# A change to a kernel

A Trainium2 kernel in raw Bass. Each change is traced through the code before it is run; then its result is given, and at the end why.

## The inputs

From the reference program:

~~~python
D_MODEL = 1024
BATCH = 1
SEQ = 128
DEPTH = 1
DEC_BATCH = 1
DEC_SEQ = 512
PAST_LEN = 128
GRID_W = 64
M_HEADS = 8
M_DK = 64
M_DV = 128
M_WIDTH = M_HEADS * M_DV
CHUNK = 64
A_HEADS = 16
KV_HEADS = 4
GROUP = A_HEADS // KV_HEADS
HEAD_DIM = 64
A_WIDTH = A_HEADS * HEAD_DIM
ROPE_THETA = 10000.0
Q_BLOCK = 128
D_FF = 2816
N_MOD = 9
EPS = 1e-6
MIX_SIZES = (M_HEADS * M_DK, M_HEADS * M_DK, M_WIDTH, M_WIDTH, 4 * M_HEADS,
             A_WIDTH, KV_HEADS * HEAD_DIM, KV_HEADS * HEAD_DIM, 2 * D_MODEL)
D_PROJ = sum(MIX_SIZES)
kernel_name = "hybrid_mlstm_gqa_flow_step"
_drawn_inputs = setup_inputs
def setup_inputs(seed: int = 0) -> dict:
    key = jax.random.key(seed)
    ks = jax.random.split(key, 24)
    nrm = jax.random.normal
    f_bias_base = jnp.stack([jnp.zeros((M_HEADS,)), jnp.linspace(3.0, 6.0, M_HEADS)])
    return {
        "x_prompt": nrm(ks[0], (BATCH, SEQ, D_MODEL), jnp.float32),
        "x_sample": nrm(ks[1], (DEC_BATCH, DEC_SEQ, D_MODEL), jnp.float32),
        "c": nrm(ks[2], (DEC_BATCH, D_MODEL), jnp.float32),
        "cache_k": nrm(ks[3], (DEC_BATCH, DEPTH, PAST_LEN, KV_HEADS, HEAD_DIM), jnp.float32),
        "cache_v": nrm(ks[4], (DEC_BATCH, DEPTH, PAST_LEN, KV_HEADS, HEAD_DIM), jnp.float32),
        "state_C": 0.5 * nrm(ks[5], (DEC_BATCH, DEPTH, 2, M_HEADS, M_DK, M_DV), jnp.float32),
        "state_n": 0.5 * nrm(ks[6], (DEC_BATCH, DEPTH, 2, M_HEADS, M_DK), jnp.float32),
        "state_m": 0.5 * nrm(ks[7], (DEC_BATCH, DEPTH, 2, M_HEADS), jnp.float32),
        "c_ctx": nrm(ks[8], (D_MODEL,), jnp.float32),
        "w_mod": 0.5 * D_MODEL ** -0.5 * nrm(ks[9], (DEPTH, D_MODEL, N_MOD * D_MODEL), jnp.float32),
        "b_mod": 0.02 * nrm(ks[10], (DEPTH, N_MOD * D_MODEL), jnp.float32),
        "norm_pre": 1.0 + 0.05 * nrm(ks[11], (DEPTH, 3, D_MODEL), jnp.float32),
        "norm_post": 1.0 + 0.05 * nrm(ks[12], (DEPTH, 3, D_MODEL), jnp.float32),
        "ffn_w_in": D_MODEL ** -0.5 * nrm(ks[13], (DEPTH, 2, D_MODEL, 2 * D_FF), jnp.float32),
        "ffn_w_out": D_FF ** -0.5 * nrm(ks[14], (DEPTH, 2, D_FF, D_MODEL), jnp.float32),
        "w_in_mix": D_MODEL ** -0.5 * nrm(ks[15], (DEPTH, D_MODEL, D_PROJ), jnp.float32),
        "mlstm_gate_bias": f_bias_base + 0.1 * nrm(ks[16], (DEPTH, 2, 2, M_HEADS), jnp.float32),
        "mlstm_norm": 1.0 + 0.05 * nrm(ks[17], (DEPTH, M_WIDTH), jnp.float32),
        "qk_norm": 1.0 + 0.05 * nrm(ks[18], (DEPTH, 2, HEAD_DIM), jnp.float32),
        "w_branch_m": M_WIDTH ** -0.5 * nrm(ks[19], (DEPTH, M_WIDTH, D_MODEL), jnp.float32),
        "w_branch_a": A_WIDTH ** -0.5 * nrm(ks[20], (DEPTH, A_WIDTH, D_MODEL), jnp.float32),
        "w_out": D_MODEL ** -0.5 * nrm(ks[21], (DEPTH, D_MODEL, D_MODEL), jnp.float32),
    }
def setup_inputs(seed=0):
    import zlib
    import numpy as np
    out = dict(_drawn_inputs(seed))
    spreads = {}
    factors = {'cache_k': 4.358,
     'cache_v': 3.71,
     'state_C': 4.986,
     'state_n': 8.0,
     'state_m': 8.0,
     'norm_post': 2.973,
     'mlstm_norm': 4.148}
    for name, (base, spread) in spreads.items():
        noise = np.random.default_rng([zlib.crc32(name.encode()), seed]).standard_normal(out[name].shape)
        drawn = base * np.exp(spread * noise) if base else spread * noise
        out[name] = __import__('jax').numpy.asarray(drawn.astype(out[name].dtype))
    for name, factor in factors.items():
        out[name] = (out[name] * factor).astype(out[name].dtype)
    return out
~~~

## The kernel

This version passes the check below. Parts that the changes do not touch are left out, as marked.

~~~python
from contextlib import ExitStack
import numpy as np
import concourse.bass as bass
from concourse import mybir
F32 = mybir.dt.float32
F32R = mybir.dt.float32r
ALU = mybir.AluOpType
ACT = mybir.ActivationFunctionType
AX = mybir.AxisListType
P = 128
D = 1024
KC = D // P
TP, TS = 128, 512
N = TP + TS
LAG = 3
BANK_A = 2
LN_EXP = "natural_log_exp_and_others"
NT = N // P
HALF = N // 2
DFF = 2816
NJ = DFF // P
PHASES = (8, 8, 6)
PAST = 128
H, DK, DV = 8, 64, 128
AH, KVH, HD = 16, 4, 64
GRID_W = 64
EPS = 1e-6
NMOD = 9
MOD_T = 4
MOD_W = MOD_T * P
MOD_FIRST = 2 * KC // MOD_T
MOD_LATER = NMOD * KC // MOD_T - MOD_FIRST
MOD_DVE = 2
MOD_K = ((0, 3), (3, 6), (6, 8))
RAWS = 4
GROUPS = ((0, slice(0, TP)), (1, slice(TP, N)))
L_GATE, L_MQ, L_MK, L_MV, L_AV, L_AK, L_AQ, L_MO, L_BM, L_BA, L_OUT, L_END = np.cumsum(
    [0, 1, 4, 4, 8, 2, 2, 8, 8, 16, 16, 8]).tolist()
FFN_TILES = 2 * NJ + KC * len(PHASES)
T_MIX = FFN_TILES
T_FFN1 = T_MIX + L_END
T_END = T_FFN1 + FFN_TILES
ROW_M, ROW_END = 2 + 2 * NT + 4 + 7, 2 + 2 * NT + 4 + 7 + 4 + 3
QK = L_MO - L_AK
NKC = L_AQ - L_AK
UNITS = NT * 4
HEADS = NT * AH
STATES = ((0, 0), (1, 0), (0, 1), (1, 4), (0, 2), (1, 3), (0, 3), (1, 2))
C_N = 6 * P + 2 * TS
R_N = H * P + 4 * P + P
V_PRE, V_POST, V_MN, V_CC, V_QG, V_KG, V_N = 72, 96, 120, 128, 144, 145, 146
class Tile:
    def __init__(self, c, i=0):
        self.c, self.i = c, i
        self.raw, self.slot = c % RAWS, c % 2
        self.n = 4 * i + c
        self.quad = i + c // 4
        self.pair = 2 * i + c // 2
    def plus(self, k):
        return Tile(self.c + k, self.i)
def build(nc, a):
    ctx = ExitStack()
    with ctx:
        def sem(name):
            return ctx.enter_context(nc.semaphore(name))
        def at(name, shape, dt, offset):
            return nc.alloc_sbuf_tensor_at(name, shape, dt, offset=offset)
        row = N * 4
        cur = [-(-nc.sbuf_base // 64) * 64]
        def place(name, shape, dt=F32):
            t = at(name, shape, dt, cur[0])
            cur[0] += -(-int(np.prod(shape[1:])) * 4 // 32) * 32
            return t
# ... lines 74 to 91 left out
        sa = [place(f"sa{s}", [P, N]) for s in range(2)]
# ... lines 93 to 113 left out
        t1 = at("t1", [H, 2, N], F32, x_at + 15360)
# ... lines 115 to 118 left out
        hm = at("hm", [P, H, N], F32, r1)
        mq = at("mq", [P, 4, N], F32, r2)
        mk = at("mk", [P, 4, N], F32, r2 + 4 * row)
# ... lines 122 to 124 left out
        tk = place("tk", [P, 3, NT, 2, H])
# ... lines 126 to 134 left out
        qw = at("qw", [P, 2, 2, P], F32, sq_at)
        hmt = at("hmt", [P, 2, 2, P], F32, sb_at + 2560)
# ... lines 137 to 150 left out
        assert max(end_m, end_a, r3 + 2 * KC * row, mw_at + (KC + 2) * MOD_W * 4) <= nc.sbuf_usable_end
        ident, ones_d, ones_h, swap = (cst[:, n * P:(n + 1) * P] for n in range(4))
        mask = [cst[:, (4 + d) * P:(5 + d) * P] for d in range(2)]
        cos, sin = cst[:, 6 * P:6 * P + TS], cst[:, 6 * P + TS:6 * P + 2 * TS]
        sel1 = rowc[:, 0:H * P].rearrange("h (g p) -> h g p", g=H)
        sel2 = rowc[:, H * P:H * P + 4 * P].rearrange("h (j p) -> h j p", j=4)
        one_row = rowc[:, H * P + 4 * P:R_N]
        psum = ctx.enter_context(nc.psum_tensor("psum", [P, 8, 512], F32))
        def half_out(slot, h):
            return psum[:, 2 * slot + h, 0:HALF]
        def qk(n):
            return ak[:, n, :] if n < NKC else aq[:, n - NKC, :]
        def both(slot):
            return psum[:, 2 * slot:2 * slot + 2, 0:HALF]
        def flat(slot):
            return psum[:, 2 * slot:2 * slot + 2, :].rearrange("p b n -> p (b n)")
        def halves(t):
            return t.rearrange("p (h n) -> p h n", h=2)
        def mod_out(n, bank=7):
            return psum[:, bank, n:n + P]
        ld_small, ld_row, ld_x = sem("ld_small"), sem("ld_row"), [sem(f"ld_x{c}") for c in range(NT)]
        raw_in = [sem(f"raw_in{s}") for s in range(RAWS)]
        raw_free = sem("raw_free")
        w_hi = sem("w_hi")
        tile_done = sem("tile_done")
        ev = [sem("ev0"), sem("ev1")]
# ... lines 177 to 193 left out
        st_in, kw_in, kv_done, st_upd = sem("st_in"), sem("kw_in"), sem("kv_done"), sem("st_upd")
        front, e_min, e_exp, qw_in, s_in = (sem(n) for n in ("front", "e_min", "e_exp", "qw_in", "s_in"))
        nums, den_s, hm_in, ss_in, hm_sc, hm_t, hm_ev = (
            sem(n) for n in ("nums", "den_s", "hm_in", "ss_in", "hm_sc", "hm_t", "hm_ev"))
# ... lines 198 to 209 left out
        def _(sp):
            def load(t, src, nk=KC):
                sp.wait_ge(raw_free, t.n + 1)
                sp.dma_start(raw[t.raw][:, 0:nk, :].rearrange("p k c -> p (k c)"), src).then_inc(raw_in[t.raw], 16)
            def load_mod(n, part):
                lo, hi = MOD_K[part]
                if not (isinstance(n, int) and n == 0):
                    sp.wait_ge(mod_mul, 2 * (KC * (n - 1) + hi))
                src = pick(a["w_mod"][:, :, lo * MOD_W:hi * MOD_W], MOD_FIRST + n)
                sp.dma_start(mw[:, lo:hi, :].rearrange("p k c -> p (k c)"), src).then_inc(mod_in[part], 16)
            def pick(tiles, n):
                if isinstance(n, int):
                    return tiles[n]
                return tiles[bass.ds(n, 1)].rearrange("o p c -> p (o c)")
# ... lines 224 to 240 left out
                    def ahead(n, u):
                        if u == 0 and not (isinstance(n, int) and n in (0, MOD_LATER - 2)):
                            load_mod(n - 1, 2)
                        elif u >= 2:
                            load_mod(n, u - 2)
                    def load_in(i):
                        for u in range(4):
                            if not (isinstance(i, int) and f == 0 and p == 0 and i == 0):
                                load(Tile(base + u, i), pick(a["w_ffn_in"], f * 2 * NJ + 2 * j0 + 4 * i + u))
                            if f == 0 and p < 2:
                                ahead(it + i, u)
                    def load_out(i):
                        for u in range(4):
                            src = a["w_ffn_out"][:, :, j0 * P:(j0 + nj) * P]
                            load(Tile(base + u, i), pick(src, f * KC + 4 * i + u), nj)
                            if f == 0:
                                ahead(it + i, u)
# ... lines 258 to 279 left out
            def mix(lo, hi):
                for l in range(lo, hi):
                    load(Tile(T_MIX + l), a["w_mix"][l])
# ... lines 283 to 285 left out
            for d in range(2):
# ... lines 287 to 289 left out
                sp.dma_start(cs[:, d, c, :, DV:DV + 1],
                             a["state_n"][0, 0, d].rearrange("(j g) (k o) -> (g k) j o", g=2, o=1),
                             allow_slow_non_contiguous=True).then_inc(st_in, 16)
            mix(RAWS, L_AV + 2)
            sp.wait_ge(row_d, ROW_M)
            sp.dma_start(a["o_m"].rearrange("a b d h -> h (a b d)"), mout[:, :],
                         allow_slow_non_contiguous=True).then_inc(misc_st, 16)
            sp.wait_ge(st_upd, 2)
            for d in range(2):
                sp.dma_start(a["o_C"][0, 0, d].rearrange("(j g) k v -> (g k) j v", g=2),
                             cp[:, d, :, 0:DV]).then_inc(misc_st, 16)
                sp.dma_start(a["o_n"][0, 0, d].rearrange("(j g) (k o) -> (g k) j o", g=2, o=1),
                             cp[:, d, :, DV:DV + 1], allow_slow_non_contiguous=True).then_inc(misc_st, 16)
            sp.wait_ge(hm_ev, UNITS)
            sp.wait_ge(misc_st, 16 * 5)
            for r in range(2):
# ... lines 306 to 309 left out
            for hh in range(2):
                sp.dma_start(ak[hh * HD:(hh + 1) * HD, NKC:2 * NKC, :], ak[(1 - hh) * HD:(2 - hh) * HD, 0:NKC, :]).then_inc(ak_sw, 16)
            mix(L_AQ + 6, L_MO + 2)
            sp.wait_ge(ck_ev, 2)
# ... lines 314 to 329 left out
        def _(pe):
            mm, tp = pe.matmul, pe.transpose
            def project(t, nk, hi, lo, ready=None, first=0):
# ... lines 333 to 343 left out
                last.then_inc(tile_done, 1)
            def project_two(t0, t1, ready, first):
                for t in (t0, t1):
                    pe.wait_ge(raw_free, t.n + 1 + RAWS)
# ... lines 348 to 362 left out
            def modulate(s):
                pe.wait_ge(mod0_in[s], 16)
                for t in range(MOD_T):
                    out = mod_out(2 * (MOD_T * s + t)).rearrange("p (o g) -> p o g", g=2)
                    for k in range(KC):
                        both_c = silc[:, :, k].rearrange("p (o g) -> p o g", o=1).broadcast_to([P, P // 2, 2])
                        last = mm(out, mw0[s][:, k, t * P:(t + 1) * P], both_c, start=(k == 0), stop=(k == KC - 1))
                return last
            def sum_mod(n):
                pe.wait_ge(mod_mul, 2 * KC * (n + 1))
                pe.wait_ge(mod_ev, n + 1)
                sum_products(7).then_inc(mod_done, 1)
            def sum_products(bank):
                for t in range(MOD_T):
                    for g in range(2):
                        last = mm(mod_out(2 * t + g, bank), macc[:, g, t * P:(t + 1) * P], ones_d, start=True, stop=True)
                return last
            def stats_y(n):
                for part, src in enumerate((rb, sq[(KC - 1) % 2])):
                    if part == 0:
                        pe.wait_ge(sq_sum, (KC - 2) * (n + 1))
                    else:
                        pe.wait_ge(ysq_in, KC * (n + 1))
                    for h in range(2):
                        last = mm(half_out(2, h), ones_d, src[:, h * HALF:(h + 1) * HALF],
                                  start=(part == 0), stop=(part == 1))
                last.then_inc(ystat_mm, 1)
            def stats(n):
                for k in range(KC):
                    pe.wait_ge(sq_in, 8 * n + k + 1)
                    for h in range(2):
                        last = mm(half_out(2, h), ones_d, sq[k % 2][:, h * HALF:(h + 1) * HALF],
                                  start=(k == 0), stop=(k == KC - 1))
                    last.then_inc(stat_mm, 1)
            pe.sem_inc(tile_done, 2)
            pe.wait_ge(ld_small, 48)
            tp(psum[:, 6, 0:P], vrow[:, :], ident)
            tp(psum[:, 6, P:V_N], vrow2[:, :], ident[0:V_N - P, 0:V_N - P]).then_inc(vec_t, 1)
            for c in range(NT):
                pe.wait_ge(ld_x[c], 16)
# ... lines 403 to 411 left out
                    def tiles_in(i, lo=0):
                        for u in range(lo, 4):
                            project(Tile(base + u, i), KC, h_hi, h_lo)
                        if f == 0 and p < 2:
                            sum_mod(it + i)
# ... lines 417 to 444 left out
            stats(1)
            def gemm(l, hi=h_hi, lo=h_lo, ready=None, first=0):
                project(Tile(T_MIX + l), KC, hi, lo, ready, first)
            def turn(jb):
                l = L_MK + jb if jb < 12 else L_AV + jb - 12
                t = Tile(T_MIX + l)
                pe.wait_ge(ev[t.slot], t.pair + 1)
                if jb >= 2:
                    pe.wait_ge(tr_ev, jb - 1)
                else:
                    pe.wait_ge(tok_ev, 2)
                src = mk[:, jb, :] if jb < 4 else sa[jb % 2][:, :]
                for c in range(NT):
                    last = tp(flat(2 + jb % 2)[:, c * P:(c + 1) * P], src[:, c * P:(c + 1) * P], ident)
                last.then_inc(tr_done, 1)
# ... lines 460 to 480 left out
            for s, (d, c) in enumerate(STATES):
                pe.wait_ge(kw_in, s + 1)
                pe.wait_ge(ones_v, 1)
                if s >= 2:
                    pe.wait_ge(st_upd, s - 1)
                else:
                    pe.wait_ge(tr_ev, 12)
                for g in range(H):
                    j, hh = g // 2, g % 2
                    last = mm(psum[hh * DK:(hh + 1) * DK, 2 * (s % 2) + j // 2, (j % 2) * (DV + 1):(j % 2 + 1) * (DV + 1)],
                              sa[s % 2][:, g * DK:(g + 1) * DK], vt[:, c, g, :], start=True, stop=True)
                last.then_inc(kv_done, 1)
            def front_of(n):
                c, j = n // 4, n % 4
                tok = slice(c * P, (c + 1) * P)
                if n == 0:
                    pe.wait_ge(tok_ev, 2)
                else:
                    pe.wait_ge(s_in, n)
                bc = psum[:, 4, :].rearrange("p (d g t) -> p d g t", d=2, g=2)
                for hh in range(2):
                    mm(bc[:, :, hh, :], sel1[:, 2 * j + hh, :], nm[:, :, tok], start=True, stop=True)
                if c > 0:
                    mm(psum[:, 5, P:3 * P].rearrange("p (d t) -> p d t", d=2), sel2[:, j, :], t1[:, :, tok],
                       start=True, stop=True)
                for hh in range(2):
                    half = slice(hh * DK, (hh + 1) * DK)
                    last = mm(psum[:, 5 + hh, 0:P], mk[half, j, tok], mq[half, j, tok], start=True, stop=True)
                last.then_inc(front, 1)
            def nums_of(n):
                c, j = n // 4, n % 4
                pe.wait_ge(s_in, n + 1)
                if n >= 2:
                    pe.wait_ge(hm_in, n - 1)
                else:
                    pe.wait_ge(st_upd, len(STATES))
                for hh in range(2):
                    half = slice(hh * DK, (hh + 1) * DK)
                    for d in range(2):
                        out = psum[:, 2 * (n % 2) + hh, d * (DV + 1):(d + 1) * (DV + 1)]
                        last = mm(out, sa[n % 2][:, (2 * d + hh) * P:(2 * d + hh + 1) * P], vt[:, c, 2 * j + hh, :],
                                  start=True, stop=(c == 0))
                        if c > 0:
                            last = mm(out, qw[half, n % 2, d, :], cs[half, d, c - 1, j, :], start=False, stop=True)
                last.then_inc(nums, 1)
            def turn_hm(n):
                pe.wait_ge(hm_sc, n + 1)
                if n >= 1:
                    pe.wait_ge(hm_ev, n)
                for hh in range(2):
                    last = tp(psum[:, 7, hh * P:(hh + 1) * P], hmt[:, n % 2, hh, :], ident)
                last.then_inc(hm_t, 1)
            front_of(0)
            for n in range(UNITS):
                if n + 1 < UNITS:
                    front_of(n + 1)
                nums_of(n)
                if n >= 2:
                    turn_hm(n - 2)
            pe.wait_ge(hm_in, UNITS)
            gemm(L_AV)
            turn_hm(UNITS - 2)
            turn_hm(UNITS - 1)
            def qk_stats(n):
                t = Tile(T_MIX + L_AK + n)
                pe.wait_ge(ev[t.slot], t.pair + 1)
                if n >= 1:
                    pe.wait_ge(qk_rb, n)
                    pe.wait_ge(rope, n)
                for h in range(2):
                    mm(half_out(2, h), ones_h, sq[n % 2][:, h * HALF:(h + 1) * HALF], start=True, stop=True)
                mm(psum[:, 6, :], swap, qk(n)[:, TP:N], start=True, stop=True).then_inc(qk_st, 1)
            for l in range(L_AV, L_MO):
                if l > L_AV:
                    gemm(l)
                if l in (L_AV + 1, L_AV + 2):
                    turn(12 + l - 1 - L_AV)
                if l == L_AK + 1:
                    pe.wait_ge(ck_in, 48)
                    pe.wait_ge(tr_ev, 14)
                    for g in range(KVH):
                        last = tp(psum[:, 7, g * PAST:(g + 1) * PAST], ck2[:, g, :, :].rearrange("s r d -> s (r d)"), ident)
                    last.then_inc(ck_t, 1)
                if l == L_AQ + 3:
                    pe.wait_ge(rope_out, NKC)
                    pe.wait_ge(ck_ev, 1)
                    for n in range(NKC):
# ... lines 568 to 590 left out
            def turn_p(k):
                c, s = k // AH, k % 2
                pe.wait_ge(p_nrm, k + 1)
                if k >= 2:
                    pe.wait_ge(ha_ev, k - 1)
                for b in range(1 if c == 0 else NT):
                    bank, o = (4 * s + 2, b) if b < BANK_A else (4 * s + 3, b - BANK_A)
                    last = tp(psum[:, bank, o * P:(o + 1) * P], sa[s][:, b * P:(b + 1) * P], ident)
                last.then_inc(atr, 1)
            def values(k):
                c, m, s = k // AH, k % AH // 2, k % 2
                pe.wait_ge(pta, k + 1)
                if c > 0:
                    pe.wait_ge(ptb, k + 1 - AH)
                tiles = [0] if c == 0 else list(range(1, NT + 1))
                for b, v in enumerate(tiles):
                    last = mm(psum[s * HD:(s + 1) * HD, 4 * s + 3, 3 * P:4 * P],
                              av[:, v, (m // 2) * HD:(m // 2 + 1) * HD], sb[s][:, b * P:(b + 1) * P],
                              start=(b == 0), stop=(b == len(tiles) - 1))
                last.then_inc(pv, 1)
# ... lines 611 to 643 left out
        def _(act):
            fn, copy = act.activation, act.copy
            def split(t):
                act.wait_ge(raw_in[t.raw], 16 * (t.quad + 1))
                act.wait_ge(tile_done, t.n + 1)
                copy(whi[t.slot][:, :, :], raw[t.raw][:, :, :]).then_inc(w_hi, 1)
            def done(t):
                act.wait_ge(tile_done, t.n + 3)
            def inv_root(n):
                fn(halves(rb[:, :]), both(2), ACT.Ln, bias=epsc[:, 0:1]).then_inc(rb_ln, 1)
                act.wait_ge(rb_ln, n + 1)
                fn(rb[:, :], rb[:, :], ACT.Exp, scale=-0.5).then_inc(rb_ready, 1)
            def stats(n, ready):
                for k in range(KC):
                    ready(k)
                    if k >= 2:
                        act.wait_ge(stat_mm, 8 * n + k - 1)
                    fn(sq[k % 2][:, :], x[:, k, :], ACT.Square).then_inc(sq_in, 1)
                act.wait_ge(stat_mm, 8 * n + KC)
                inv_root(2 * n)
            def square_y(l, m, t):
                act.wait_ge(ev[t.slot], t.pair + 1)
                if m >= 2:
                    act.wait_ge(sq_sum, (KC - 2) * l + max(m - 2, 1))
                else:
                    act.wait_ge(stat_mm, KC * (l + 1))
                fn(sq[m % 2][:, :], y[:, m, :], ACT.Square).then_inc(ysq_in, 1)
                act.wait_ge(ysq_in, KC * l + m + 1)
                for g, cols in GROUPS:
                    last = fn(y[:, m, cols], y[:, m, cols], ACT.Copy, scale=post_s[:, l, m, g:g + 1])
                last.then_inc(y_in, 1)
            def root_y(l):
                act.wait_ge(ystat_mm, l + 1)
                inv_root(2 * l + 1)
            def normed(l):
                for k in range(KC):
                    act.wait_ge(pre_t, 8 * l + k + 1)
                    if k >= 2:
                        act.wait_ge(h_rdy, 8 * l + k - 1)
                    for g, cols in GROUPS:
                        last = fn(sb[k % 2][:, cols], sa[k % 2][:, cols], ACT.Identity,
                                  bias=mod[:, 3 * l * KC + k, g:g + 1], scale=pre_s[:, l, k, g:g + 1])
                    last.then_inc(pre_h, 1)
                    act.wait_ge(pre_h, 8 * l + k + 1)
                    copy(h_hi[:, k, :], sb[k % 2][:, :]).then_inc(pre_hi, 1)
            act.wait_ge(v_ready, 1)
            fn(silc[:, :, :], vT[:, V_CC:V_QG].rearrange("p (g k) -> p g k", g=2), ACT.Silu).then_inc(silc_ready, 1)
            for k in range(0, KC, 2):
                act.wait_ge(x_t, k + 1)
# ... lines 693 to 700 left out
            def ffn(f, base):
                j0 = 0
                for p, nj in enumerate(PHASES):
                    with act.Fori(0, nj // 2) as i:
                        for u in range(4):
                            t = Tile(base + u, i)
                            s = t.c // 2 % 2
                            if u % 2 == 0:
                                done(t)
                                fn(halves(sa[s][:, :]), both(t.slot), ACT.Silu).then_inc(ev[t.slot], 1)
                                split(t.plus(2))
                            else:
# ... lines 713 to 718 left out
                    def outs(t, m):
                        done(t)
                        if p == 0:
                            dst = y[:, bass.ds(m, 1), :].rearrange("p o (h n) -> p (o h) n", h=2)
                            copy(dst, both(t.slot)).then_inc(ev[t.slot], 1)
# ... lines 724 to 743 left out
            for l in range(L_AV):
# ... lines 745 to 762 left out
                if l == L_GATE:
                    act.wait_ge(row_d, 1)
                    fn(t1[:, :, :], t1[:, :, :], ACT.Exp, scale=-1.0).then_inc(row_a, 1)
                    act.wait_ge(row_a, 1)
                    fn(t1[:, :, :], t1[:, :, :], ACT.Ln, bias=epsc[0:H, 1:2]).then_inc(row_a, 1)
                if l == L_MK - 1:
                    act.wait_ge(row_d, ROW_END)
                    fn(ar[:, :, :], ar[:, :, :], ACT.Exp).then_inc(row_a, 1)
                    fn(t1[:, :, :], t1[:, :, :], ACT.Exp).then_inc(row_a, 1)
                    fn(gf[:, :, :], gf[:, :, :], ACT.Exp).then_inc(row_a, 1)
                    fn(gm[:, :, :], gm[:, :, :], ACT.Exp, scale=-1.0).then_inc(row_a, 1)
            def squares(n):
                act.wait_ge(hm_in, n + 1)
                for hh in range(2):
                    last = fn(sq[1][:, (2 * (n % 2) + hh) * P:(2 * (n % 2) + hh + 1) * P], hmt[:, n % 2, hh, :], ACT.Square, accum_out=ss[:, n % 2, hh:hh + 1])
                last.then_inc(ss_in, 1)
                act.wait_ge(ss_in, 3 * n + 1)
                fn(ss[:, n % 2, :], ss[:, n % 2, :], ACT.Ln, bias=epsc[:, 0:1], scale=1.0 / DV).then_inc(ss_in, 1)
                act.wait_ge(ss_in, 3 * n + 2)
                fn(ss[:, n % 2, :], ss[:, n % 2, :], ACT.Exp, scale=-0.5).then_inc(ss_in, 1)
            def store_hm(n):
                c, j = n // 4, n % 4
                act.wait_ge(hm_t, n + 1)
                for hh in range(2):
                    g = 2 * j + hh
                    last = fn(hm[:, g, c * P:(c + 1) * P], psum[:, 7, hh * P:(hh + 1) * P], ACT.Copy,
                              scale=vT[:, V_MN + g:V_MN + g + 1])
                last.then_inc(hm_ev, 1)
            for n in range(UNITS):
                act.wait_ge(e_min, n + 1)
                fn(sa[n % 2][:, 0:4 * P], sa[n % 2][:, 0:4 * P], ACT.Exp).then_inc(e_exp, 1)
                if n >= 3:
                    store_hm(n - 3)
                if n >= 1:
                    squares(n - 1)
            squares(UNITS - 1)
            for n in range(UNITS - 3, UNITS):
                store_hm(n)
            def inv_rms(e):
                act.wait_ge(qk_st, e + 1)
                if e >= 1:
                    act.wait_ge(rope_out, e)
                fn(halves(rb[:, :]), both(2), ACT.Ln, bias=epsc[:, 0:1]).then_inc(qk_rb, 1)
                act.wait_ge(qk_rb, e + 1)
                fn(rb[:, :], rb[:, :], ACT.Exp, scale=-0.5).then_inc(qk_rs, 1)
            for l in range(L_AV, L_MO):
                t = Tile(T_MIX + l)
                done(t)
                if l < L_AK:
# ... lines 812 to 824 left out
            def take_p(k):
                c, s = k // AH, k % 2
                act.wait_ge(atr, k + 1)
                if k >= 2:
                    act.wait_ge(pv, k - 1)
                w = P if c == 0 else BANK_A * P
                copy(sb[s][:, 0:w], psum[:, 4 * s + 2, 0:w]).then_inc(pta, 1)
            def store_ha(k):
                c, m, s = k // AH, k % AH // 2, k % 2
                half = slice(s * HD, (s + 1) * HD)
                act.wait_ge(pv, k + 1)
                copy(ha[half, m, c * P:(c + 1) * P], psum[half, 4 * s + 3, 3 * P:4 * P]).then_inc(ha_ev, 1)
            for k in range(HEADS):
                c, s = k // AH, k % 2
# ... lines 839 to 851 left out
            def high(k, dst, src, ready, count, out):
                act.wait_ge(ready, count)
                copy(dst[:, k, :], src).then_inc(out, 1)
            for l in range(L_MO, L_END):
                t = Tile(T_MIX + l)
                done(t)
                if l < L_BM:
                    m = l - L_MO
                    if m >= 2:
                        act.wait_ge(mg, m - 1)
                    fn(halves(sa[m % 2][:, :]), both(t.slot), ACT.Sigmoid).then_inc(ev[t.slot], 1)
                elif l < L_OUT:
                    m, gate = (l - L_BM) % 16 // 2, (l - L_BM) % 2 == 0
                    if gate:
                        if m >= 2:
                            v = t.plus(-3)
                            act.wait_ge(ev[v.slot], v.pair + 1)
                        fn(halves(sa[m % 2][:, :]), both(t.slot), ACT.Sigmoid).then_inc(ev[t.slot], 1)
                else:
                    m = l - L_OUT
# ... lines 872 to 900 left out
        def _(dve):
            tt, ts, stt, copy = dve.tensor_tensor, dve.tensor_scalar, dve.scalar_tensor_tensor, dve.tensor_copy
            steps = [0]
            def step(ins):
                steps[0] += 1
                ins.then_inc(dv, 1)
                dve.wait_ge(dv, steps[0])
            def split(t):
                dve.wait_ge(w_hi, t.n + 1)
                tt(wlo[t.slot][:, :, :], raw[t.raw][:, :, :], whi[t.slot][:, :, :].bitcast(F32),
                   ALU.subtract).then_inc(raw_free, 1)
            def done(t):
                dve.wait_ge(tile_done, t.n + 3)
            def inverse(n):
                dve.wait_ge(rb_ready, n + 1)
            def normed(l):
                def low(k):
                    dve.wait_ge(pre_hi, 8 * l + k + 1)
                    tt(h_lo[:, k, :], sb[k % 2][:, :], h_hi[:, k, :].bitcast(F32), ALU.subtract).then_inc(h_rdy, 1)
                for k in range(KC):
                    if k >= 2:
                        dve.wait_ge(pre_h, 8 * l + k - 1)
                    tt(sa[k % 2][:, :], x[:, k, :], rb[:, :], ALU.mult).then_inc(pre_t, 1)
                    if k >= 1:
                        low(k - 1)
                low(KC - 1)
            def add_square(l, m):
                dve.wait_ge(ysq_in, KC * l + m + 1)
                if m == 1:
                    tt(rb[:, :], sq[0][:, :], sq[1][:, :], ALU.add).then_inc(sq_sum, 1)
                elif m >= 2:
                    dve.wait_ge(sq_sum, (KC - 2) * l + m - 1)
                    tt(rb[:, :], rb[:, :], sq[m % 2][:, :], ALU.add).then_inc(sq_sum, 1)
            def residual(l):
                def add(k):
                    dve.wait_ge(post_t, 8 * l + k + 1)
                    tt(x[:, k, :], x[:, k, :], sa[k % 2][:, :], ALU.add).then_inc(x_upd, 1)
                for k in range(KC):
                    if k >= 2:
                        dve.wait_ge(x_upd, 8 * l + k - 1)
                    dve.wait_ge(y_in, KC * l + k + 1)
                    tt(sa[k % 2][:, :], y[:, k, :], rb[:, :], ALU.mult).then_inc(post_t, 1)
                    if k >= 1:
                        add(k - 1)
                add(KC - 1)
            def per_group(col):
                return vT[:, col:col + KC].rearrange("p (k o) -> p k o", o=1).broadcast_to([P, KC, 2])
            def scales(l, which):
                if which == "pre":
                    step(stt(pre_s[:, l, :, :], mod[:, (3 * l + 1) * KC:(3 * l + 2) * KC, :], 1.0,
                             per_group(V_PRE + l * KC), ALU.add, ALU.mult))
                else:
                    stt(post_s[:, l, :, :], mod[:, (3 * l + 2) * KC:(3 * l + 3) * KC, :], 0.5 if l != 1 else 1.0,
                        per_group(V_POST + l * KC), ALU.mult, ALU.mult).then_inc(post_ready, 1)
            def over_k(w, ks, done_mul, before):
                for k in ks:
                    for g in range(2):
                        acc, by = macc[:, g, :], silc[:, g, k:k + 1]
                        if k == 0:
                            last = ts(acc, w[:, k, :], by, None, ALU.mult)
                        else:
                            dve.wait_ge(done_mul, before + 2 * k + g - 1)
                            last = stt(acc, w[:, k, :], by, acc, ALU.mult, ALU.add)
                        last.then_inc(done_mul, 1)
            def multiply(n, part):
                dve.wait_ge(mod_in[part], 16 * (n + 1))
                over_k(mw, range(*MOD_K[part]), mod_mul, 2 * KC * n)
            def take_mod(n):
                dve.wait_ge(mod_done, n + 2)
                take_sums(MOD_T * (MOD_FIRST + n), 7)
            def take_sums(lo, bank):
                bias = vT[:, bass.ds(lo, MOD_T)].rearrange("p (t o) -> p t o", o=1).broadcast_to([P, MOD_T, 2])
                stt(mod[:, bass.ds(lo, MOD_T), :], mod_out(0, bank)[:, 0:2 * MOD_T].rearrange("p (t g) -> p t g", g=2),
                    float(D), bias, ALU.mult, ALU.add).then_inc(mod_ev, 1)
# ... lines 975 to 1029 left out
                    def outs(t, m):
                        if p > 0:
                            done(t)
                            yv = y[:, bass.ds(m, 1), :].rearrange("p o (h n) -> p (o h) n", h=2)
                            tt(yv, yv, both(t.slot), ALU.add).then_inc(ev[t.slot], 1)
# ... lines 1035 to 1067 left out
            stt(pre_s[:, 2, :, :], mod[:, 7 * KC:8 * KC, :], 1.0, per_group(V_PRE + 2 * KC),
                ALU.add, ALU.mult).then_inc(mod_ready, 1)
            inverse(1)
            residual(0)
# ... lines 1072 to 1074 left out
            def take_turned(jb):
                dve.wait_ge(tr_done, jb + 1)
                if jb < 4:
                    dst = mkt[:, :, jb * P:(jb + 1) * P]
                elif jb < 12:
                    dst = vt[:, :, jb - 4, 0:DV]
                else:
                    dst = av[:, 0:NT, (jb - 12) * P:(jb - 11) * P]
                copy(dst, flat(2 + jb % 2)[:, 0:N].rearrange("p (c t) -> p c t", c=NT)).then_inc(tr_ev, 1)
            rows = [0]
            def row_step(ins, wait=True):
                rows[0] += 1
                ins.then_inc(row_d, 1)
                if wait:
                    dve.wait_ge(row_d, rows[0])
            def forget():
                t = Tile(T_MIX)
                dve.wait_ge(ev[t.slot], t.pair + 1)
                row_step(stt(t1[:, :, :], gf[:, :, :], -1.0, gf[:, :, :], ALU.mult, ALU.max))
# ... lines 1094 to 1119 left out
                def tiles(v):
                    return v[:, :, :].rearrange("h d (c t) -> h (d c) t", t=P)
                def spread(v):
                    return v[:, :, :].rearrange("h d (c o) -> h (d c) o", o=1).broadcast_to([H, 2 * NT, P])
# ... lines 1124 to 1127 left out
            def take_gates():
                dve.wait_ge(tok_t, 2)
                copy(tk[:, :, :, :, :].rearrange("p q c d h -> p (q c d h)"), psum[:, 4, 0:3 * NT * 2 * H]).then_inc(tok_ev, 1)
                copy(ab[:, :, :].rearrange("p j c -> p (j c)"), psum[:, 5, 0:8 * NT]).then_inc(tok_ev, 1)
                dve.wait_ge(tok_ev, 2)
            dve.wait_ge(x_spill, 16)
            for l in range(L_AV):
                split(Tile(T_MIX + l + 2))
                if l == 0:
                    dve.wait_ge(tile_done, 2 + T_MIX)
                    dve.memset(vt[:, :, :, DV:DV + 1], 1.0).then_inc(ones_v, 1)
                    forget()
                if l == 1:
# ... lines 1141 to 1147 left out
            for s in range(len(STATES) + 1):
                if s < len(STATES):
# ... lines 1150 to 1153 left out
                    tt(sa[s % 2][:, 0:H * DK].rearrange("p (h k) -> p h k", h=H),
                       mkt[:, c, :].rearrange("p (h k) -> p h k", h=H), w, ALU.mult).then_inc(kw_in, 1)
                if s >= 1:
                    d, c = STATES[s - 1]
# ... lines 1158 to 1163 left out
                    else:
                        if s >= 3:
                            dve.wait_ge(st_upd, s - 2)
                        for j in range(4):
                            to = c - 1 + (1 if d == 0 else -1)
                            last = stt(cs[:, d, to, j, :], cs[:, d, c - 1, j, :], ab[:, j, d * NT + c:d * NT + c + 1],
                                       psum[:, 2 * s1 + j // 2, (j % 2) * (DV + 1):(j % 2 + 1) * (DV + 1)],
                                       ALU.mult, ALU.add)
                    last.then_inc(st_upd, 1)
            def decays(n):
                c, j = n // 4, n % 4
                dve.wait_ge(front, n + 1)
                if n >= 2:
                    dve.wait_ge(nums, n - 1)
                e = sa[n % 2][:, 0:4 * P].rearrange("p (d g t) -> p d g t", d=2, g=2)
                for d in range(2):
                    for hh in range(2):
                        o = (2 * d + hh) * P
                        last = stt(e[:, d, hh, :], psum[:, 4, o:o + P], tk[:, 0, c, d, 2 * j + hh:2 * j + hh + 1],
                                   mask[d], ALU.add, ALU.min)
                last.then_inc(e_min, 1)
                if c > 0:
                    q = mq[:, j, c * P:(c + 1) * P].rearrange("p (o t) -> p o t", o=1).broadcast_to([P, 2, P])
                    tt(qw[:, n % 2, :, :], q, psum[:, 5, P:3 * P].rearrange("p (d t) -> p d t", d=2), ALU.mult)
                dve.wait_ge(e_exp, n + 1)
                for hh in range(2):
                    s = psum[:, 5 + hh, 0:P].rearrange("p (o t) -> p o t", o=1).broadcast_to([P, 2, P])
                    last = tt(e[:, :, hh, :], e[:, :, hh, :], s, ALU.mult)
                last.then_inc(s_in, 1)
            def outputs(n):
                c, j, s = n // 4, n % 4, n % 2
                dve.wait_ge(nums, n + 1)
                v = psum[:, 2 * s:2 * s + 2, 0:2 * (DV + 1)].rearrange("p g (d v) -> p g d v", d=2)
                dv_, num = v[:, :, :, DV:DV + 1].rearrange("p g d o -> p g (d o)"), v[:, :, :, 0:DV]
                floor = tk[:, 2, c, :, 2 * j:2 * j + 2].rearrange("p d g -> p g d")
                stt(den[:, :, :], dv_, -1.0, floor, ALU.mult, ALU.max).then_inc(den_s, 1)
                dve.wait_ge(den_s, 4 * n + 1)
                tt(den[:, :, :], den[:, :, :], dv_, ALU.max).then_inc(den_s, 1)
                dve.wait_ge(den_s, 4 * n + 2)
                dve.reciprocal(den[:, :, :], den[:, :, :]).then_inc(den_s, 1)
                dve.wait_ge(den_s, 4 * n + 3)
                tmp = sb[0][:, 0:4 * P].rearrange("p (g d v) -> p g d v", g=2, d=2)
                for hh in range(2):
                    r = den[:, hh, :].rearrange("p (d o) -> p d o", o=1).broadcast_to([P, 2, DV])
                    last = tt(tmp[:, hh, :, :], num[:, hh, :, :], r, ALU.mult)
                last.then_inc(den_s, 1)
                dve.wait_ge(den_s, 4 * n + 4)
                if n >= 2:
                    dve.wait_ge(hm_t, n - 1)
                tt(hmt[:, s, :, :], tmp[:, :, 0, :], tmp[:, :, 1, :], ALU.add).then_inc(hm_in, 1)
            def scale_hm(n):
                dve.wait_ge(ss_in, 3 * n + 3)
                r = ss[:, n % 2, :].rearrange("p (g o) -> p g o", o=1).broadcast_to([P, 2, DV])
                tt(hmt[:, n % 2, :, :], hmt[:, n % 2, :, :], r, ALU.mult).then_inc(hm_sc, 1)
            dve.wait_ge(kv_done, len(STATES))
            dve.wait_ge(st_upd, len(STATES))
            for n in range(UNITS):
                decays(n)
                if n >= 1:
                    outputs(n - 1)
                if n >= 2:
                    scale_hm(n - 2)
            outputs(UNITS - 1)
            scale_hm(UNITS - 2)
            scale_hm(UNITS - 1)
            def turn_halves(e):
                dst = qk(e)
                lat = dst[:, TP:N]
                dve.wait_ge(qk_st, e + 1)
                tt(sb[0][:, 0:TS], psum[:, 6, :], sin, ALU.mult).then_inc(rope, 1)
                tt(lat, lat, cos, ALU.mult).then_inc(rope_c, 1)
                dve.wait_ge(rope_c, 2 * e + 1)
                tt(lat, lat, sb[0][:, 0:TS], ALU.add).then_inc(rope_c, 1)
                dve.wait_ge(rope_c, 2 * e + 2)
                dve.wait_ge(qk_rs, e + 1)
                tt(dst, dst, rb[:, :], ALU.mult).then_inc(rope_out, 1)
            for l in range(L_AV, L_MO):
                split(Tile(T_MIX + l + 2))
# ... lines 1242 to 1252 left out
            def top(k):
                c, s = k // AH, k % 2
                w = P if c == 0 else N
                dve.wait_ge(sc, k + 1)
                dve.reduce_max(amax[:, s:s + 1], flat(2 * s)[:, 0:w], AX.X).then_inc(nmx, 1)
                dve.wait_ge(nmx, 2 * k + 1)
                ts(amax[:, s:s + 1], amax[:, s:s + 1], -HD ** -0.5, None, ALU.mult).then_inc(nmx, 1)
            def divide(k):
                c, s = k // AH, k % 2
                w = P if c == 0 else N
                dve.wait_ge(aexp, k + 1)
                dve.reciprocal(arec[:, s:s + 1], asum[:, s:s + 1]).then_inc(rcp, 1)
                dve.wait_ge(rcp, k + 1)
                ts(sa[s][:, 0:w], sa[s][:, 0:w], arec[:, s:s + 1], None, ALU.mult).then_inc(p_nrm, 1)
            def take_last(k):
                s = k % 2
                dve.wait_ge(atr, k + 1)
                dve.wait_ge(pv, k - 1)
                copy(sb[s][:, BANK_A * P:N], psum[:, 4 * s + 3, 0:N - BANK_A * P]).then_inc(ptb, 1)
# ... lines 1272 to 1277 left out
            def low_m(m):
                dve.wait_ge(mg_hi, m + 1)
                tt(m_lo[:, m, :], sb[m % 2][:, :], m_hi[:, m, :].bitcast(F32), ALU.subtract).then_inc(mg_lo, 1)
            for l in range(L_MO, L_END):
                t = Tile(T_MIX + l)
                split(t.plus(2))
                if l < L_BM:
                    m = l - L_MO
                    dve.wait_ge(ev[t.slot], t.pair + 1)
                    if m >= 2:
                        dve.wait_ge(mg_lo, m - 1)
                    tt(sb[m % 2][:, :], hm[:, m, :], sa[m % 2][:, :], ALU.mult).then_inc(mg, 1)
                    if m >= 1:
                        low_m(m - 1)
                elif l < L_OUT:
# ... lines 1293 to 1297 left out
                    elif l < L_BA:
                        done(t)
                        tt(halves(y[:, m, :]), halves(sa[m % 2][:, :]), both(t.slot), ALU.mult).then_inc(ev[t.slot], 1)
                    else:
                        done(t)
                        if m >= 2:
                            dve.wait_ge(y_sum, m - 1)
                        else:
                            dve.wait_ge(mg_lo, KC)
                        tt(halves(sb[m % 2][:, :]), halves(sa[m % 2][:, :]), both(t.slot), ALU.mult).then_inc(ev[t.slot], 1)
                        dve.wait_ge(ev[t.slot], t.pair + 1)
                        tt(y[:, m, :], y[:, m, :], sb[m % 2][:, :], ALU.add).then_inc(y_sum, 1)
# ... lines 1310 to 1341 left out
    tok = np.arange(TS)
# ... lines 1343 to 1354 left out
def lay_out(i):
    f = lambda n: np.asarray(i[n])
    def tiles(w, order=None):
        k, n = w.shape
        w = w.reshape(k // P, P, n // P, P).transpose(2, 1, 0, 3)
        return w.reshape(n // P, P, k)
# ... lines 1361 to 1363 left out
    mq, mk, mv, mo, mg, aq, ak, av, bg = np.split(mix, np.cumsum(sizes)[:-1], axis=1)
    gates = np.tile(mg.reshape(D, 4, 1, H), (1, 1, 4, 1)).reshape(D, P)
    def paired(g, w):
        return np.stack([tiles(g), tiles(w)], 1).reshape(2 * KC, P, D)
# ... lines 1368 to 1386 left out
OUTS = (("o_yp", (1, TP, D)), ("o_ys", (1, TS, D)), ("o_k", (PAST, KVH * HD)), ("o_v", (PAST, KVH * HD)),
        ("o_C", (1, 1, 2, H, DK, DV)), ("o_n", (1, 1, 2, H, DK)), ("o_m", (1, 1, 2, H)))
def kernel(**inputs):
# ... lines 1390 to 1393 left out
    for name, v in lay_out(inputs).items():
        v = np.ascontiguousarray(v)
        arrays[f"in_{name}"] = v
        a[name] = nc.dram_tensor(f"in_{name}", v.shape, mybir.dt.from_np(v.dtype), kind="ExternalInput").ap()
    for name, shape in OUTS:
        a[name] = nc.dram_tensor(name, shape, F32, kind="ExternalOutput").ap()
    a["x_keep"] = nc.dram_tensor("x_keep", (P, KC * N), F32, kind="Internal").ap()
# ... lines 1401 to 1407 left out
~~~

## The check

Each version is built for the chip and then run in the instruction-level simulator with its race detector on. The run must end, and the outputs must be finite and agree with the reference within bounds. A version can fail by a data race, a semaphore race, a deadlock, NaN or inf, wrong values, a read of memory that it has not written, or a refusal by the build. The simulator fills memory that was never written with NaN and refuses most reads of bytes that still belong to an earlier tile.

## Change 1, to the kernel above

~~~diff
--- before.py
+++ after.py
@@ -160,6 +160,8 @@
             return psum[:, 2 * slot + h, 0:HALF]
         def qk(n):
             return ak[:, n, :] if n < NKC else aq[:, n - NKC, :]
+        def front_bank(n):
+            return 2 + 3 * (n % 2)
         def both(slot):
             return psum[:, 2 * slot:2 * slot + 2, 0:HALF]
         def flat(slot):
@@ -493,31 +495,33 @@
             def front_of(n):
                 c, j = n // 4, n % 4
                 tok = slice(c * P, (c + 1) * P)
-                if n == 0:
+                if n < 2:
                     pe.wait_ge(tok_ev, 2)
+                    pe.wait_ge(st_upd, len(STATES))
                 else:
-                    pe.wait_ge(s_in, n)
-                bc = psum[:, 4, :].rearrange("p (d g t) -> p d g t", d=2, g=2)
+                    pe.wait_ge(s_in, n - 1)
+                fb = front_bank(n)
+                bc = psum[:, fb, :].rearrange("p (d g t) -> p d g t", d=2, g=2)
                 for hh in range(2):
                     mm(bc[:, :, hh, :], sel1[:, 2 * j + hh, :], nm[:, :, tok], start=True, stop=True)
                 if c > 0:
-                    mm(psum[:, 5, P:3 * P].rearrange("p (d t) -> p d t", d=2), sel2[:, j, :], t1[:, :, tok],
+                    mm(psum[:, fb + 1, P:3 * P].rearrange("p (d t) -> p d t", d=2), sel2[:, j, :], t1[:, :, tok],
                        start=True, stop=True)
                 for hh in range(2):
                     half = slice(hh * DK, (hh + 1) * DK)
-                    last = mm(psum[:, 5 + hh, 0:P], mk[half, j, tok], mq[half, j, tok], start=True, stop=True)
+                    last = mm(psum[:, fb + 1 + hh, 0:P], mk[half, j, tok], mq[half, j, tok], start=True, stop=True)
                 last.then_inc(front, 1)
             def nums_of(n):
                 c, j = n // 4, n % 4
                 pe.wait_ge(s_in, n + 1)
+                if n >= 1:
+                    pe.wait_ge(hm_in, n)
                 if n >= 2:
-                    pe.wait_ge(hm_in, n - 1)
-                else:
-                    pe.wait_ge(st_upd, len(STATES))
+                    pe.wait_ge(hm_ev, n - 1)
                 for hh in range(2):
                     half = slice(hh * DK, (hh + 1) * DK)
                     for d in range(2):
-                        out = psum[:, 2 * (n % 2) + hh, d * (DV + 1):(d + 1) * (DV + 1)]
+                        out = psum[:, hh, d * (DV + 1):(d + 1) * (DV + 1)]
                         last = mm(out, sa[n % 2][:, (2 * d + hh) * P:(2 * d + hh + 1) * P], vt[:, c, 2 * j + hh, :],
                                   start=True, stop=(c == 0))
                         if c > 0:
@@ -525,20 +529,19 @@
                 last.then_inc(nums, 1)
             def turn_hm(n):
                 pe.wait_ge(hm_sc, n + 1)
+                pe.wait_ge(hm_in, min(n + 2, UNITS))
                 if n >= 1:
                     pe.wait_ge(hm_ev, n)
                 for hh in range(2):
-                    last = tp(psum[:, 7, hh * P:(hh + 1) * P], hmt[:, n % 2, hh, :], ident)
+                    last = tp(psum[:, hh, 3 * P:4 * P], hmt[:, n % 2, hh, :], ident)
                 last.then_inc(hm_t, 1)
             front_of(0)
             for n in range(UNITS):
                 if n + 1 < UNITS:
                     front_of(n + 1)
-                nums_of(n)
                 if n >= 2:
                     turn_hm(n - 2)
-            pe.wait_ge(hm_in, UNITS)
-            gemm(L_AV)
+                nums_of(n)
             turn_hm(UNITS - 2)
             turn_hm(UNITS - 1)
             def qk_stats(n):
@@ -551,8 +554,7 @@
                     mm(half_out(2, h), ones_h, sq[n % 2][:, h * HALF:(h + 1) * HALF], start=True, stop=True)
                 mm(psum[:, 6, :], swap, qk(n)[:, TP:N], start=True, stop=True).then_inc(qk_st, 1)
             for l in range(L_AV, L_MO):
-                if l > L_AV:
-                    gemm(l)
+                gemm(l)
                 if l in (L_AV + 1, L_AV + 2):
                     turn(12 + l - 1 - L_AV)
                 if l == L_AK + 1:
@@ -785,18 +787,22 @@
                 act.wait_ge(hm_t, n + 1)
                 for hh in range(2):
                     g = 2 * j + hh
-                    last = fn(hm[:, g, c * P:(c + 1) * P], psum[:, 7, hh * P:(hh + 1) * P], ACT.Copy,
+                    last = fn(hm[:, g, c * P:(c + 1) * P], psum[:, hh, 3 * P:4 * P], ACT.Copy,
                               scale=vT[:, V_MN + g:V_MN + g + 1])
                 last.then_inc(hm_ev, 1)
-            for n in range(UNITS):
+            def weights(n):
                 act.wait_ge(e_min, n + 1)
                 fn(sa[n % 2][:, 0:4 * P], sa[n % 2][:, 0:4 * P], ACT.Exp).then_inc(e_exp, 1)
-                if n >= 3:
-                    store_hm(n - 3)
+            weights(0)
+            for n in range(UNITS):
+                if n + 1 < UNITS:
+                    weights(n + 1)
+                if n >= 2:
+                    store_hm(n - 2)
                 if n >= 1:
                     squares(n - 1)
             squares(UNITS - 1)
-            for n in range(UNITS - 3, UNITS):
+            for n in range(UNITS - 2, UNITS):
                 store_hm(n)
             def inv_rms(e):
                 act.wait_ge(qk_st, e + 1)
@@ -1179,21 +1185,23 @@
                 for d in range(2):
                     for hh in range(2):
                         o = (2 * d + hh) * P
-                        last = stt(e[:, d, hh, :], psum[:, 4, o:o + P], tk[:, 0, c, d, 2 * j + hh:2 * j + hh + 1],
+                        last = stt(e[:, d, hh, :], psum[:, front_bank(n), o:o + P], tk[:, 0, c, d, 2 * j + hh:2 * j + hh + 1],
                                    mask[d], ALU.add, ALU.min)
                 last.then_inc(e_min, 1)
                 if c > 0:
                     q = mq[:, j, c * P:(c + 1) * P].rearrange("p (o t) -> p o t", o=1).broadcast_to([P, 2, P])
-                    tt(qw[:, n % 2, :, :], q, psum[:, 5, P:3 * P].rearrange("p (d t) -> p d t", d=2), ALU.mult)
+                    tt(qw[:, n % 2, :, :], q, psum[:, front_bank(n) + 1, P:3 * P].rearrange("p (d t) -> p d t", d=2), ALU.mult)
+            def weighted(n):
+                e = sa[n % 2][:, 0:4 * P].rearrange("p (d g t) -> p d g t", d=2, g=2)
                 dve.wait_ge(e_exp, n + 1)
                 for hh in range(2):
-                    s = psum[:, 5 + hh, 0:P].rearrange("p (o t) -> p o t", o=1).broadcast_to([P, 2, P])
+                    s = psum[:, front_bank(n) + 1 + hh, 0:P].rearrange("p (o t) -> p o t", o=1).broadcast_to([P, 2, P])
                     last = tt(e[:, :, hh, :], e[:, :, hh, :], s, ALU.mult)
                 last.then_inc(s_in, 1)
             def outputs(n):
                 c, j, s = n // 4, n % 4, n % 2
                 dve.wait_ge(nums, n + 1)
-                v = psum[:, 2 * s:2 * s + 2, 0:2 * (DV + 1)].rearrange("p g (d v) -> p g d v", d=2)
+                v = psum[:, 0:2, 0:2 * (DV + 1)].rearrange("p g (d v) -> p g d v", d=2)
                 dv_, num = v[:, :, :, DV:DV + 1].rearrange("p g d o -> p g (d o)"), v[:, :, :, 0:DV]
                 floor = tk[:, 2, c, :, 2 * j:2 * j + 2].rearrange("p d g -> p g d")
                 stt(den[:, :, :], dv_, -1.0, floor, ALU.mult, ALU.max).then_inc(den_s, 1)
@@ -1217,12 +1225,15 @@
                 tt(hmt[:, n % 2, :, :], hmt[:, n % 2, :, :], r, ALU.mult).then_inc(hm_sc, 1)
             dve.wait_ge(kv_done, len(STATES))
             dve.wait_ge(st_upd, len(STATES))
+            decays(0)
             for n in range(UNITS):
-                decays(n)
+                if n + 1 < UNITS:
+                    decays(n + 1)
+                weighted(n)
+                if n >= 2:
+                    scale_hm(n - 2)
                 if n >= 1:
                     outputs(n - 1)
-                if n >= 2:
-                    scale_hm(n - 2)
             outputs(UNITS - 1)
             scale_hm(UNITS - 2)
             scale_hm(UNITS - 1)
~~~

### Trace

1. Hunks, with UNITS = 20.
- `front_bank(n)`: 2 for even n, 5 for odd n, so banks 2-4 and 5-7.
- `front_of`: writes fb, fb+1, fb+2. It waits on `tok_ev` 2 and `st_upd` 8 for n < 2, else on `s_in` n-1.
- `nums_of`: output always in banks 0, 1, columns 0:258. It waits on `s_in` n+1, `hm_in` n, `hm_ev` n-1.
- `turn_hm`: output in banks 0, 1, columns 384:512, with a new wait `hm_in` min(n+2, 20). The PE loop becomes front(n+1), turn_hm(n-2), nums(n). `pe.wait_ge(hm_in, UNITS)` and the early `gemm(L_AV)` are removed.
- `gemm(L_AV)` moves into the later loop.
- ACT: `store_hm` reads banks 0, 1; `weights` is split off; the loop is weights(n+1), store_hm(n-2), squares(n-1).
- DVE: `decays` reads fb; `weighted` is split off; `outputs` reads banks 0:2; the loop is decays(n+1), weighted(n), scale_hm(n-2), outputs(n-1).

2. Queue orders. Names: F front, T turn_hm, N nums, W weights, S store_hm, Q squares, D decays, G weighted, H scale_hm, O outputs.
- PE: F0 | F1 N0 | F2 N1 | F3 T0 N2 | F4 T1 N3 | ... | T17 N19 | T18 T19.
- ACT: W0 | W1 | W2 Q0 | W3 S0 Q1 | W4 S1 Q2 | ... | S17 Q18 | Q19 S18 S19.
- DVE: D0 | D1 G0 | D2 G1 O0 | D3 G2 H0 O1 | D4 G3 H1 O2 | ... | G19 H17 O18 | O19 H18 H19.

3. The waits as dependencies.
- F(n) needs G(n-2) (`s_in >= n-1`).
- N(n) needs G(n), O(n-1) (`hm_in >= n`) and S(n-2) (`hm_ev >= n-1`).
- T(n) needs H(n), O(n+1) (`hm_in >= n+2`) and S(n-1).
- D(n) needs F(n) and, by the unchanged `dve.wait_ge(nums, n - 1)`, N(n-2).
- G(n) needs W(n); W(n) needs D(n).
- O(n) needs N(n) and, by `hm_t >= n-1`, T(n-2).
- H(n) needs Q(n); Q(n) needs O(n); S(n) needs T(n).

4. Do the first trips advance? F0 and F1 need `st_upd` 8, which the state loop raises before D0. The state matmuls precede F0 on PE, so the count is reachable. D0 gives `e_min` 1, D1 gives 2, W0 and W1 run, G0 gives `s_in` 1. N0 gives `nums` 1. F2 needs `s_in >= 1` and runs, `front` 3. D2 needs `front` 3 and `nums >= 1` and runs. W2 runs. G1 gives `s_in` 2. O0 needs `nums` 1 and gives `hm_in` 1. N1 needs `s_in` 2 and `hm_in` 1, and gives `nums` 2. Q0 runs, `ss_in` 3. Nothing has stalled so far.

5. Trip 2. F3 needs `s_in >= 2` and runs. T0 needs `hm_sc` 1 and `hm_in` 2. On DVE, D3 needs `front` 4 and `nums` 2, both met. G2 needs W2, done. H0 needs `ss_in` 3, met, giving `hm_sc` 1. O1 needs `nums` 2 and gives `hm_in` 2. T0 runs, `hm_t` 1. N2 needs `s_in` 3, `hm_in` 2, `hm_ev` 1. On ACT, W3 needs D3, done, and S0 needs `hm_t` 1 and gives `hm_ev` 1. N2 runs, `nums` 3. Q1 follows.

6. Trip 3 and a middle trip. F4 needs `s_in` 3 from G2. D4 needs `nums` 3 from N2. G3 needs W3, H1 needs Q1, O2 needs `nums` 3 and `hm_t` 1. T1 then has `hm_sc` 2, `hm_in` 3, `hm_ev` 1. W4, S1 and N3 follow. For n = 10: F11 needs G9; D11 needs N9; H8 needs Q8 of ACT trip 9; O9 needs N9 and T7; T8, S8, N10 follow. The end: O19 needs N19 and `hm_t` 18 (T17); T18 needs `hm_in` 20 and H18; T19 needs S18. No cycle exists in these loops.

7. Are banks 0, 1 ever used by two engines at once? The Trainium skill, PSUM — Partial Sum Buffer, says disjoint columns of one bank still collide, so all four users need an order. O(n-1) to T(n-2): `hm_in >= n`. T to S: `hm_t`. S(n-2) to N(n): `hm_ev >= n-1`. N(n) to O(n): `nums`. O(0) to N(1): `hm_in >= 1`. The increment of `hm_in` sits on the last instruction of O, after `den_s` 4n+4 has covered its PSUM reads. O19 against S17: N19 waited `hm_ev` 18. The chain is complete. T's `start` clears written-bits of the bank, but each N group begins with `start=True` and T never falls inside a group.

8. Front banks. F(n) overwrites what D(n-2) and G(n-2) read; `s_in >= n-1` is raised by G's last instruction, behind D(n-2) on the FIFO DVE queue, as `s_in` covered `decays` before. F0 writes banks 2-4, where the state update read banks 2, 3: `st_upd >= 8` closes it, and also covers N0 on banks 0, 1, behind F0 on PE. F1 writes 5-7; `tok_ev` 2 covers bank 5, and `tr_ev` 12 was waited in the state loop. The two row halves write fb+1 and fb+2, separate banks, and `bc` fills 512 columns of one bank.

9. SBUF. D(n+1) writes `sa` and `qw` slot (n+1)%2, last read by N(n-1): `nums >= n` orders it. `qw` is written in D(n) and published by G(n)'s `s_in`; D(n+1) now lies between them on the same queue. G(n) writes `sa` after `e_exp`. O(n) writes `hmt[:, s]`: T(n-2) is covered by `hm_t >= n-1`, which implies H(n-2) and Q(n-2). H(n-2) touches slot n%2 and O(n-1) the other slot. `ss` slot n%2: Q(n) waits on O(n), which waited T(n-2), which waited H(n-2). These all close.

10. The removed `hm_in >= UNITS` and the moved gemm. T18 waits `hm_in >= 20`, so that wait survives on PE. `gemm(L_AV)` has n = T_MIX + 25 = 68 + 25 = 93, slot 1, so `half_out` names banks 2, 3, last read by G18; N19 waited `s_in` 20. `gemm(L_AV + 1)` has slot 0, banks 0, 1, where T19 now leaves data that S19 reads. T19 waited only `hm_ev >= 19`, so S19 needs another link. ACT runs S19 before `done(t)` and the evacuation of tile 93, whose `ev` is for slot 1. The slot-0 `ev` of tile 92 was raised before the mLSTM loop. `project_two` and `gemm` take weights through `raw_free >= t.n + 1 + RAWS`-style waits, fed by ACT's `split` then DVE's. DVE's `split(T_MIX + l + 2)` over `range(L_AV)` reaches tile l = 26, so tiles 93 and 94 are both split before the mLSTM loop. Tile 94's weights therefore impose no wait after S19.

11. Following tile 94. The body of `project` is left out. The printed lines give no path from `hm_ev` 20 to PE before `gemm(L_AV + 1)`: in the loop, `gemm(l)` for l = 26 comes directly after gemm(25), and `turn(12)`, which waits on tile 93's `ev`, comes after it. `sp.wait_ge(hm_ev, UNITS)` gates later loads only. Formerly S19 read bank 7 and needed no such link. PE's write of bank 0 and ACT's read in S19 are thus unordered, even though gemm(25) probably gives S19 time to finish. The columns 0:320 and 384:512 are disjoint, but the bank is shared.

12. Weighing. No deadlock, no illegal operand, no unwritten read was found. The one open pair is `gemm(L_AV + 1)` writing banks 0, 1 against `store_hm(19)` reading them, which no printed wait orders. An extra wait in `project`, or a check that goes by bytes or by actual overlap, would leave a pass. The forecast is a PSUM bank conflict reported as a race.

Verdict before the run: it fails with a data race (chance of passing: 42 in 100).

### Result

The version failed with a data race.

~~~text
PsumBankConflict: PSUM bank conflict (core 0): PE WRITE(psum) and the earlier Activation READ(psum) both use PSUM bank 0, partitions 0-31, and nothing orders them: the earlier instruction is Activation instruction #403 and engine PE is only synchronized with Activation instructions through #402.
Prior Instruction I-11232 : ACT Activation wait:S[hm_t]>=20 out=[dt.float32@hm_98_set+4352:[[5120, 128], [1, 128]]] in=[dt.float32@psum_set+384:[[4096, 128], [1, 128]], 0, dt.float32@vT_51_set+126:[[146, 128], [1, 1]], 0] func=ActivationFunctionType.Copy 
Current Instruction I-4465 :  PE Matmult wait:S[ev0]>=43 out=[dt.float32@psum_set:[[4096, 128], [1, 320]]] in=[dt.float32r@h_hi_60_set:[[5120, 128], [1, 320]], dt.float32r@whi0_66_set:[[1024, 128], [1, 128]]] start_tensor_calc=True stop_tensor_calc=False tile_size=(128, 128) tile_position=(0, 0) 
~~~

## Trying a fix

Step 11 found this fault. PE's write to bank 0 with `S[ev0]>=43` is `gemm(L_AV + 1)`; Activation #403, waiting `hm_t` 20, is the `hh` 0 read of `store_hm(19)`. By the printed cumsum L_AV is 17, so the tile is 86, not 94. PE needs `hm_ev` 20 before it.

~~~diff
--- before.py
+++ after.py
@@ -555,4 +555,6 @@
                 mm(psum[:, 6, :], swap, qk(n)[:, TP:N], start=True, stop=True).then_inc(qk_st, 1)
             for l in range(L_AV, L_MO):
+                if l == L_AV + 1:
+                    pe.wait_ge(hm_ev, UNITS)
                 gemm(l)
                 if l in (L_AV + 1, L_AV + 2):
~~~

`hm_ev` 20 is raised by the second read of `store_hm(19)`, so both bank reads precede tile 86's first write. `store_hm(19)` needs only `turn_hm(19)`, which PE issues before either gemm, so no cycle forms. Tile 85 goes to banks 2 and 3, already released by `s_in` 20, and `turn(12)` and `turn(13)` use banks released by the same count. The remaining risk is a second conflict hidden in left-out lines. Chance of passing: 90 in 100.

The patched version passed the check.

The pass confirms that the wait on `hm_ev` 20 orders the reported pair and that no further fault showed in the simulator; the patched version was not run on a chip. The patch cures the fault and keeps the change whole. It gives up only the overlap of `gemm(L_AV + 1)` with `store_hm(19)`. The same wait placed before the loop would also serve, but it would hold `gemm(L_AV)` back too.

## Why change 1 failed

The rule, in the Trainium skill, PSUM — Partial Sum Buffer: two engines on one bank and quadrant need an order, even at disjoint columns. Before the change `store_hm` read bank 7, while slots 0 and 1 use banks 0 to 3.

On a chip an overlap raises a collision error and corrupts the read; `gemm(L_AV)` running in between likely makes overlap rare (not run).

The trace in hindsight. Steps 10 and 11 decided it and named the reported pair.

Step 10, "T_MIX + 25 = 68 + 25 = 93": `L_AV` is 17, so the tile is 85; tiles "92" and "94" are 84 and 86, and "reaches tile l = 26" is l = 18. The parities agree, so slots and banks held. Step 10, banks 2, 3 "last read by G18": `weighted(18)` reads banks 3 and 4; `decays(18)` last reads bank 2. Step 11, "l = 26", "gemm(25)", "tile 93's `ev`": 18, 17, tile 85.

Steps 10 and 11 rested on left-out lines of `project`. The message settles step 12's doubts: nothing orders the pair, and the check goes by bank, not bytes or timing.

To carry over. When a change moves a pipeline's PSUM output into a bank that the next phase's matmuls also write, check the last trip: the first such matmul must be ordered after the last read, here by a wait for the reader's full count (`hm_ev >= UNITS`), since the in-loop wait stops one short and disjoint columns do not separate two engines in one bank and quadrant.
